# A change to a kernel

A Trainium2 kernel in raw Bass. Each change is traced through the code before it is run; then its result is given, and at the end why.

## The inputs

From the reference program:

~~~python
D_MODEL = 1024
BATCH = 1
SEQ = 256
DEPTH = 1
HEAD_DIM = 64
MOBA_HEADS = 8
MOBA_WIDTH = MOBA_HEADS * HEAD_DIM
MOBA_BLOCK = 256
MOBA_TOPK = 3
MOBA_Q_CHUNK = 16
DIFF_HEADS = 4
DIFF_QK_DIM = HEAD_DIM
DIFF_V_DIM = 2 * HEAD_DIM
DIFF_WIDTH = DIFF_HEADS * DIFF_V_DIM
MIX_WIDTH = MOBA_WIDTH + DIFF_WIDTH
IN_SPLITS = (MOBA_WIDTH, MOBA_WIDTH, MOBA_WIDTH,
             DIFF_HEADS * 2 * DIFF_QK_DIM, DIFF_HEADS * 2 * DIFF_QK_DIM, DIFF_WIDTH)
IN_COLS = sum(IN_SPLITS)
ATTN_Q_BLOCK = 128
ROPE_THETA = 10000.0
EPS = 1e-6
NEG_INF = -1e30
PEER_HEADS = 8
PEER_NKEYS = 128
PEER_EXPERTS = PEER_NKEYS * PEER_NKEYS
PEER_DK = 256
PEER_HALF = PEER_DK // 2
PEER_TOPK = 16
PEER_TOK_CHUNK = 128
DEPTH_2 = 2
N_HEADS = D_MODEL // HEAD_DIM
BRANCH_WIDTH = N_HEADS * HEAD_DIM
N_MIXERS = 2
DILATED_PAIRS = ((128, 1), (512, 4), (2048, 16))
N_DIL_GROUPS = len(DILATED_PAIRS)
T5_BUCKETS = 32
T5_MAX_DISTANCE = 1024
GRID_W = 64
NA_ROWS = 8
NA_COLS = 16
NA_COL_BLOCK = 16
def setup_inputs(seed=0):
    out = dict(first_inputs(seed))
    for name, value in second_inputs(seed + 1).items():
        if name != "x":
            out[name + "_2"] = value
    return out
def setup_inputs(seed=0):
    import zlib
    import numpy as np
    out = dict(_drawn_inputs(seed))
    spreads = {}
    factors = {'attn_norm': 4.313,
     'q_norm_moba': 8.0,
     'k_norm_moba': 8.0,
     'q_norm_diff': 8.0,
     'k_norm_diff': 8.0,
     'lambda_k1': 10.8,
     'lambda_q2': 8.0,
     'lambda_k2': 8.0,
     'moba_out_gain': 8.0,
     'diff_out_gain': 8.0,
     'ffn_norm': 8.0,
     'norm_gain_2': 8.0,
     'a_q_gain_2': 8.0,
     'a_k_gain_2': 8.0,
     't5_bias_2': 8.0,
     'b_q_gain_2': 8.0,
     'b_k_gain_2': 8.0,
     'b_rpb_2': 7.646}
    for name, (base, spread) in spreads.items():
        noise = np.random.default_rng([zlib.crc32(name.encode()), seed]).standard_normal(out[name].shape)
        drawn = base * np.exp(spread * noise) if base else spread * noise
        out[name] = __import__('jax').numpy.asarray(drawn.astype(out[name].dtype))
    for name, factor in factors.items():
        out[name] = (out[name] * factor).astype(out[name].dtype)
    return out
~~~

## The kernel

This version passes the check below. Parts that the changes do not touch are left out, as marked.

~~~python
import math
from contextlib import ExitStack
import numpy as np
import concourse.bass as bass
from concourse import mybir
F32 = mybir.dt.float32
F32R = mybir.dt.float32r
U32 = mybir.dt.uint32
I32 = mybir.dt.int32
ALU = mybir.AluOpType
ACT = mybir.ActivationFunctionType
AX = mybir.AxisListType
P = 128
SEQ = 256
NT = SEQ // P
D = 1024
KD = D // P
HD = 64
# ... lines 19 to 22 left out
NKEYS = 128
HEADS_P = 8
TOPK = 16
SLOTS = HEADS_P * TOPK
FINE = 8
# ... lines 28 to 39 stand in the diff
GRID_W = 64
RPB_C = 31
REL_ROWS = 7
PAD_C = 127
SKEW = 384
RES = 4
RUN = SEQ // RES
# ... lines 47 to 55 left out
def shape_constants():
# ... lines 57 to 62 left out
    half, exact = T5_BUCKETS // 2, T5_BUCKETS // 4
# ... lines 64 to 70 left out
    t, k = np.arange(SEQ), np.arange(SEQ)
    causal = np.where(k[None, :] <= t[:, None], 0, MASKED).astype(f).reshape(NT, P, SEQ).transpose(1, 0, 2)
    qc = (GRID_W - 1) - np.arange(P) % GRID_W
    start = np.clip(qc - 8, 0, GRID_W - 16)
    kc = np.arange(GRID_W)
# ... lines 76 to 82 stand in the diff
        "c_causal": np.ascontiguousarray(causal),
        "c_onehot": onehot,
        "c_band": band,
        "c_near": near,
        "c_iota": np.tile(np.arange(P, dtype=f), (P, 1)),
    }
def laid_out(inputs):
# ... lines 90 to 93 left out
    half = w1.shape[1] // 2
# ... lines 95 to 104 left out
    rows = dup([mq, mq, mk, mk, a["q_norm_diff"][0].reshape(-1), a["k_norm_diff"][0].reshape(-1)] +
# ... lines 106 to 125 left out
COLUMNS = {"attn": 0, "ffn": KD, "mix_a": 2 * KD, "mix_b": 3 * KD, "q_a": 4 * KD, "k_a": 4 * KD + 3,
# ... lines 127 to 129 left out
def wait(eng, sem, value):
    if isinstance(value, int) and value <= 0:
        return
    eng.wait_ge(sem, value)
# ... lines 134 to 184 left out
class Pieces:
    def __init__(self, nc, ctx, name, groups, gated, w_dram, depth=2, raw=None):
        self.groups, self.depth = groups, depth
        self.ring = groups
        self.source = list(range(groups + gated))
        self.cols = [P if g == groups else 3 * P for g in self.source]
        self.raw = raw or [ctx.enter_context(nc.sbuf_tensor(f"{name}_raw{b}", [P, KD, 3 * P], F32)) for b in range(depth)]
        self.landed = [[ctx.enter_context(nc.semaphore(f"{name}_landed{b}_{h}")) for h in range(2)] for b in range(depth)]
        self.name, self.w = name, w_dram
        self.plain_first, self.first_whole = False, False
# ... lines 195 to 197 left out
    def buffer(self, par, j):
        return (self.ring * par + j) % self.depth
# ... lines 200 to 207 left out
    def load(self, sp, q, par, j):
        b = self.buffer(par, j)
        n = self.cols[j] // P
        for h in range(2):
            k = slice(KD // 2 * h, KD // 2 * (h + 1))
            sp.dma_start(self.raw[b][:, k, 0:self.cols[j]].rearrange("p k (n c) -> p k n c", n=n),
                         self.w[q][:, k, 3 * self.source[j]:3 * self.source[j] + n, :]).then_inc(self.landed[b][h], 16)
# ... lines 215 to 223 left out
        split, low = [-4, -3, 0, 1, 5, 6], [-3, -2, 1, 2, 6, 7]
# ... lines 225 to 228 left out
        split, low = [-11, -8, -3, -2], [-10, -7, -2, -1]
# ... lines 230 to 236 left out
        split, low, turn_y = [], [], 3
        sums, norm, turn_qk = [8], 8, [12]
    chunks = groups * NT + (kind == "bias")
# ... lines 240 to 258 left out
def attention_phase(nc, name, pieces, *, n_pairs, kinds, groups, hT, yT, cons, q_gain=None, k_gain=None,
# ... lines 260 to 265 left out
    chunks = qkv[:NT] + ["gate"] + qkv[NT:] if groups > 1 else qkv + ["gate"] * gated
# ... lines 267 to 301 left out
        return sum(len(units[k]) for k in kinds[:max(q, 0)])
# ... lines 303 to 312 left out
        lo, hi = last_step + 1, n_pairs - 2
# ... lines 314 to 325 left out
    with ExitStack() as c:
        def sb(n, s, dt=F32):
            return c.enter_context(nc.sbuf_tensor(f"{name}_{n}", s, dt))
        def ps(n, s):
            return c.enter_context(nc.psum_tensor(f"{name}_{n}", s, F32))
        def sem(n):
            return c.enter_context(nc.semaphore(f"{name}_{n}"))
# ... lines 333 to 339 left out
        ssum, root, hm, na, nb = [sb(n, [P, nr]) for n in ("ssum", "root", "hm", "na", "nb")]
# ... lines 341 to 356 left out
            next_sum, next_hm, next_b = [sb(f"next_{n}", [P, NT]) for n in ("sum", "hm", "b")]
            next_r = after["root"] if "root" in after else sb("next_r", [P, NT])
# ... lines 359 to 371 left out
            second = sb("second", [P, SEQ])
# ... lines 373 to 385 left out
        projected, x_added = sem("projected"), sem("x_added")
# ... lines 387 to 796 left out
        def _(dve):
# ... lines 798 to 857 left out
            def output(q, qb):
# ... lines 859 to 886 left out
                last = dve.tensor_tensor(ona[:].rearrange("p t (j c) -> p t j c", j=2),
# ... lines 888 to 959 left out
                dve.tensor_tensor(first_window(lead["full"], n), first_banks[n].rearrange("p k (i r) -> p k r i", r=RES),
                                  lead["gain"][:, 4 * b:4 * b + 4].unsqueeze(2).unsqueeze(3).broadcast_to([P, 4, RES, P // RES]),
                                  ALU.mult).then_inc(first_full, 1)
# ... lines 963 to 965 left out
                dve.tensor_tensor(first_window(hT[1], n), first_window(lead["full"], n), first_window(hT[0], n).bitcast(F32),
                                  ALU.subtract).then_inc(first_low, 1)
# ... lines 968 to 990 left out
                dve.tensor_tensor(window(after["full"], n), turned_banks[n], after["gain"][:, 4 * b:4 * b + 4].unsqueeze(2).broadcast_to([P, 4, P]),
                                  ALU.mult).then_inc(next_full, 1)
            def next_low(n):
                dve.wait_ge(next_high, n + 1)
                dve.tensor_tensor(window(after["hT"][1], n), window(after["full"], n), window(after["hT"][0], n).bitcast(F32), ALU.subtract)
# ... lines 996 to 1010 left out
def opening_phase(nc, d, sbt, scratch, pieces, gain, whole, staged, zeros, stored, pad_zeroed, late, rows, rows_banded):
    x, ident = sbt["x"], sbt["ident"]
    with ExitStack() as c:
        def sb(n, s, dt=F32):
            return c.enter_context(nc.sbuf_tensor(f"open_{n}", s, dt))
        def sem(n):
            return c.enter_context(nc.semaphore(f"open_{n}"))
        table = sb("table", [3 * N_HEADS, T5_BUCKETS])
# ... lines 1019 to 1030 left out
        sum_ready, root_ready, h_ready, turned = [sem(n) for n in ("sum", "root", "h", "turned")]
# ... lines 1032 to 1063 left out
        def _(pe):
# ... lines 1065 to 1067 left out
            pe.transpose(pst[0:T5_BUCKETS, 0:3 * N_HEADS], table[:], ident[0:48, 0:48]).then_inc(table_turned, 1)
# ... lines 1069 to 1077 left out
        def _(dve):
# ... lines 1079 to 1094 left out
            dve.wait_ge(table_turned, 1)
            dve.tensor_copy(tableT[:], pst[0:T5_BUCKETS, 0:3 * N_HEADS]).then_inc(tableT_ready, 1)
            dve.wait_ge(columns_in, 16)
            for n in range(2 * NT):
                window(n)
# ... lines 1100 to 1123 stand in the diff
    def project(self, pe, n):
        for h in range(2):
            self.half(pe, n, h)
    def gelu(self, act, g, into):
        act.wait_ge(self.projected, 4 * g + 4)
        act.activation(into, self.u[g % 2][:], ACT.Gelu).then_inc(self.taken, 1)
def select_phase(nc, d, hT, hT_at, whole, sbt, raw, landed_q, table, table_at, h_row, chunks, up_in):
    HP = 2 * HEADS_P
    NW = 4
    Q = 8
    GROUPS = P // Q
    BATCH = 4
    BATCHES = GROUPS // BATCH
    COARSE = P // FINE
    PART = SLOTS // 2
    weights, x = d["route"], sbt["x"]
    sparse = table[:, 0].rearrange("p n t -> p (n t)")
    dense = table[:, 1].rearrange("p n t -> p (n t)")
    gathered = [sparse[:, b * D:(b + 1) * D] for b in range(GATHERS)]
    after_ring = sparse[:, GATHERS * D:]
# ... lines 1144 to 1165 stand in the diff
        def sem(n):
            return c.enter_context(nc.semaphore(f"select_{n}"))
        bestv, gate = [sb(n, [P, NT, SLOTS]) for n in ("bestv", "gate")]
        columns_of = sb("columns_of", [P, 4, NT * SLOTS])
        index, (coarse, fine) = [[columns_of[:, 2 * a + b].rearrange("p (t s) -> p t s", t=NT) for b in range(2)] for a in range(2)]
# ... lines 1171 to 1176 stand in the diff
        slots = c.enter_context(nc.psum_tensor("select_slots", [P, NT, 4, P], F32))
# ... lines 1178 to 1205 stand in the diff
            for hp in range(2, HP):
                b = hp % NW
                for h in range(2):
                    k = slice(KD // 2 * h, KD // 2 * (h + 1))
                    pool.wait_ge(w_highs, hp * 2 + (h - 3))
                    pool.tensor_tensor(w_low[b % 2][:, k], raw[b][:, k], w_high[b % 2][:, k].bitcast(F32),
                                       ALU.subtract).then_inc(w_lows, 1)
# ... lines 1213 to 1219 stand in the diff
        def _(pe):
            def queries(hp):
                b = hp % NW
                wait(pe, q_kept, hp - 1)
                if hp == 2:
                    pe.wait_ge(row_low, 2)
                for k in range(KD):
# ... lines 1227 to 1230 left out
                    if k % (KD // 2) == 0:
                        pe.wait_ge(w_lows, hp * 2 + (k // (KD // 2) - 3))
# ... lines 1233 to 1235 left out
            def scores_of(hp):
                b = hp % NW
                pe.wait_ge(q_kept, hp + 1)
                if hp < 2:
                    pe.wait_ge(landed_q[b], 16)
                wait(pe, s_saved, hp - 1)
                for t in range(NT):
                    mm = pe.matmul(sp_[b % 2][:, t * P:(t + 1) * P], qh[b % 2][:, t * P:(t + 1) * P], raw[b][:, KD, :],
                                   start=True, stop=True)
                mm.then_inc(s_ready, 1)
            def columns(t, n, src, ready):
                pe.wait_ge(cols_ready, ready)
                return pe.transpose(slots[:, t, n, :], src[:, t, :], sbt["ident"][:])
# ... lines 1249 to 1259 stand in the diff
                if hp > 0:
                    scores_of(hp - 1)
            scores_of(HP - 1)
            for n in range(BEFORE):
                chunks.project(pe, n)
# ... lines 1265 to 1282 left out
        def _(act):
            def weight_high(hp):
                b = hp % NW
                act.wait_ge(landed_q[b], hp // NW * 16 + 16)
                if hp > 3:
                    act.wait_ge(q_ready, hp - 1)
                for h in range(2):
                    k = slice(KD // 2 * h, KD // 2 * (h + 1))
                    act.activation(w_high[b % 2][:, k], raw[b][:, k], ACT.Copy).then_inc(w_highs, 1)
# ... lines 1292 to 1297 stand in the diff
                    weight_high(hp + 1)
                act.wait_ge(q_ready, hp + 1)
                wait(act, s_ready, hp - 1)
                act.activation(qh[hp % 2], (chunks.u[hp] if hp < 2 else qp[hp % 2])[:, 0:SEQ], ACT.Copy).then_inc(q_kept, 1)
                if hp > 0:
                    save(hp - 1)
            save(HP - 1)
            for g in range(BEFORE // 4):
                chunks.gelu(act, g, dense[:, g * 512:(g + 1) * 512])
# ... lines 1307 to 1312 stand in the diff
                act.activation(table[:, 1, BEFORE:, t], gp[g % 2].rearrange("p q i -> p i q")[:, BEFORE:], ACT.Copy).then_inc(g_kept, 1)
# ... lines 1314 to 1319 stand in the diff
                chunks.gelu(act, g, late_gelu[n % WAITING])
            act.wait_ge(dots_done, 1)
            act.activation(act_u[:], u[:], ACT.Gelu).then_inc(u_ready, 1)
            for g in range(GROUPS):
# ... lines 1324 to 1329 stand in the diff
        def _(dve):
            second_row_low(dve, hT, whole, row_high, row_low)
            def top16(of):
                for r in range(2):
                    for values, left, v, ix in of:
                        dve.max(v(r), left if r else values)
                    dve.drain()
                    for values, left, v, ix in of:
                        dve.max_index(ix(r), v(r), left if r else values)
                        if r == 0:
                            dve.match_replace(left, v(r), values, -3.0e38)
                    dve.drain()
            def halves(t, h):
# ... lines 1343 to 1376 stand in the diff
                dve.drain()
                dve.tensor_copy(expert[:, at], number[:, at]).then_inc(chosen, 1)
            def dots(lo, hi):
                for s in range(lo, hi):
                    b = s % GATHERS
                    dve.wait_ge(gather_in[b], s // GATHERS * 16 + 16)
                    dve.tensor_tensor_reduce(gathered[b], gathered[b], h_row[:], 1.0, 0.0, ALU.mult, ALU.add, u[:, s:s + 1]).then_inc(dotted, 1)
            def digit(t, n, part):
                q, b = slice(n * BATCH * Q, (n + 1) * BATCH * Q), n % 2
                if part < 2:
                    of, base = ((coarse_of[b], COARSE), (fine_of[b], FINE))[part]
                    dve.tensor_tensor(of[:], sbt["iota"][:, 0:base].unsqueeze(1).broadcast_to([P, BATCH * Q, base]),
                                      slotT[:, t, 1 + part, q].unsqueeze(2).broadcast_to([P, BATCH * Q, base]), ALU.is_equal)
# ... lines 1390 to 1393 left out
            def onehots(t, g):
                m = (1 - t) * GROUPS + g
                b, n = m % 2, g // BATCH
                if g % BATCH == 0:
                    dve.drain()
                q = slice(g % BATCH * Q, g % BATCH * Q + Q)
                wait(dve, g_ready, m - 1)
# ... lines 1401 to 1409 stand in the diff
                t = slice(g * Q, (g + 1) * Q)
                dve.wait_ge(g_kept, g + 1)
                dve.tensor_tensor(table[:, 1, 0:BEFORE, t], table[:, 1, 0:BEFORE, t], gp[g % 2].rearrange("p q i -> p i q")[:, 0:BEFORE],
                                  ALU.mult).then_inc(merged, 1)
            def join(g, other):
                rows = dense[:, g * 512:(g + 1) * 512]
# ... lines 1416 to 1445 stand in the diff
                                         v[:, :, 0:1].broadcast_to([P, HEADS_P, TOPK]), ALU.subtract)
            last.then_inc(shifted_ready, 1)
            dve.tensor_scalar(eighth, index[0], 1.0 / FINE, -0.5 + 0.5 / FINE, ALU.mult, ALU.add)
            dve.drain().then_inc(cols_ready, 1)
            dve.tensor_scalar(eighth, eighth, WHOLE, None, ALU.add)
            dve.drain()
            dve.tensor_scalar(coarse, eighth, -WHOLE, None, ALU.add).then_inc(cols_ready, 1)
            dve.drain()
            dve.scalar_tensor_tensor(fine, coarse, -float(FINE), index[0], ALU.mult, ALU.add).then_inc(cols_ready, 1)
# ... lines 1455 to 1460 left out
            for t in range(NT):
                v = gate[:, t, :].rearrange("p (h k) -> p h k", k=TOPK)
                last = dve.tensor_tensor(v, v, ginv[:, t, :].unsqueeze(2).broadcast_to([P, HEADS_P, TOPK]), ALU.mult)
            last.then_inc(cols_ready, 1)
            dots(at, at + DOTS_TURN)
            at += DOTS_TURN
# ... lines 1467 to 1473 stand in the diff
                if g < GROUPS:
                    onehots(1, g)
                if g > 0:
                    merge(g - 1)
                dots(at, at + DOTS_GROUP)
                at += DOTS_GROUP
            first, last = BEFORE // 4, (NKEYS - TAIL) // 4
# ... lines 1481 to 1499 left out
def experts_phase(nc, up, table, hT, x, spare, raw, up_in, sums, ident):
    with ExitStack() as c:
        def sb(n, s, dt=F32):
            return c.enter_context(nc.sbuf_tensor(f"experts_{n}", s, dt))
        def sem(n):
            return c.enter_context(nc.semaphore(f"experts_{n}"))
# ... lines 1506 to 1524 left out
        def _(sp):
            def load(n, b):
                sp.wait_ge(u_low, n - (UP_RING - 1))
                sp.dma_start(raw_u[b], up[n]).then_inc(up_in[b], 16)
# ... lines 1529 to 1532 left out
        def _(pe):
# ... lines 1534 to 1536 left out
            def add(n, b):
# ... lines 1538 to 1568 left out
        def _(dve):
            def low(n, b):
# ... lines 1571 to 1579 left out
            for t in range(NT):
                dve.wait_ge(rows_done, t + 1)
                for h in range(2):
                    dve.tensor_tensor(x[:, t, h * 512:(h + 1) * 512], x[:, t, h * 512:(h + 1) * 512],
                                      acc[:, 2 * t + h, :], ALU.add).then_inc(x_added, 1)
# ... lines 1585 to 1590 left out
def build(nc, d, out):
    ctx = ExitStack()
    with ctx:
        def sb(n, s, dt=F32, c=ctx, side="left"):
            return c.enter_context(nc.sbuf_tensor(n, s, dt, side=side))
        def sem(n):
            return ctx.enter_context(nc.semaphore(n))
        sbt = {"ident": sb("ident", [P, P]), "near": sb("near", [P, GRID_W]),
               "columns": sb("columns", [P, N_COLUMNS]), "x": sb("x", [P, NT, D]), "minus_lam": sb("minus_lam", [P, 1]),
               "sums": sb("sums", [P, NT])}
        hT_at = -(-nc.sbuf_base // 32) * 32
        hT = [sb(f"hT_{n}", [P, KD, SEQ], F32R) for n in ("high", "low")]
        x = sbt["x"]
        scratch = {"rows": nc.dram_tensor("bias_rows", (3 * N_HEADS, SHIFTS, P), F32).ap(),
# ... lines 1605 to 1607 left out
        def output_weights(c, name, w):
            wo = c.enter_context(nc.sbuf_tensor(name, [P, KD, D], F32))
            landed = [c.enter_context(nc.semaphore(f"{name}_{h}")) for h in range(2)]
            def load(sp, part):
                k = slice(2 * part, 2 * part + 2)
                sp.dma_start(wo[:, k, :], w[:, k, :]).then_inc(landed[part // 2], 16)
            return wo, landed, load
        whole = sb("whole", [P, KD, SEQ])
        with ExitStack() as c0:
            sbt["iota"], sbt["root"] = sb("iota", [P, P], c=c0), sb("root", [P, NT], c=c0)
            raw = [sb(f"ring{b}", [P, KD + 1, P], c=c0) for b in range(RING)]
            landed_q = [sem(f"route_landed{b}") for b in range(4)]
            c1 = c0.enter_context(ExitStack())
            plain_u = [c1.enter_context(nc.psum_tensor(f"plain_u{b}", [P, 512], F32)) for b in range(2)]
            def first_queries(pe, full):
                for b in range(2):
                    pe.wait_ge(landed_q[b], 16)
                    for k in range(KD):
                        if b == 0 and k % 4 == 0:
                            pe.wait_ge(full, k // 4 + 1)
                        pe.matmul(plain_u[b][:, 0:P], raw[b][:, k, :], whole[:, k, 0:P], start=k == 0, stop=k == KD - 1,
                                  skip_group_check=True)
            with ExitStack() as c:
                first = {k: sb(k, v, c=c) for k, v in (("cos", [P, NT, HD]), ("sin", [P, NT, HD]), ("causal", [P, NT, SEQ]),
# ... lines 1632 to 1635 left out
                stored, pad_zeroed, late = sem("bias_stored"), sem("pad_zeroed"), sem("late")
                rows, prod = sb("bias_row", [3 * N_HEADS, 2 * SEQ], c=c), sb("lam_prod", [P, 2, HD], c=c)
                lsum, lexp, ldif = [sb(k, [P, n], c=c) for k, n in (("lam_sum", 2), ("lam_exp", 2), ("lam_dif", 1))]
                rows_banded, rows_ready, lsum_ready, lexp_ready = [sem(n) for n in ("rows_banded", "rows_ready", "lam_sums", "lam_exps")]
# ... lines 1640 to 1667 left out
                wo, landed, load_wo = output_weights(c, "wo1", d["wo1"])
                def store_pad(sp):
                    sp.wait_ge(rows_ready, 1)
                    sp.dma_start(scratch["rows"], staged[:]).then_inc(stored, 16)
                    sp.wait_ge(pad_zeroed, 16)
                    sp.dma_start(scratch["pad"][:, :, 48:48 + RPB_C], d["rpb"][:, 4:4 + REL_ROWS, :]).then_inc(stored, 16)
                def finish_first(sp):
                    for b in range(4):
                        sp.dma_start(raw[b][:], d["route"][b]).then_inc(landed_q[b], 16)
                    sp.wait_ge(stored, 32)
                    sp.wait_ge(late, 32)
                attention_phase(nc, "block1", pieces, n_pairs=8, kinds=["causal"] * 4 + ["diff"] * 4, groups=1, hT=whole, yT=yT,
                                cons=sbt, minus_lam=sbt["minus_lam"][:], ahead=store_pad, beside={"vector": scales, "scalar": shifted_rows}, behind=load_wo, finish=finish_first, x=x, wo=wo,
                                wo_landed=landed, fills=FILLS_1, after={"gain": column("ffn", KD), "full": whole, "hT": hT, "root": sbt["root"]},
                                banks={"ot": plain_u[0], "yp": plain_u[1]}, follow=first_queries)
            with ExitStack() as c:
                table_at = -(-nc.sbuf_base // 32) * 32
                table = sb("table", [P, NT, NKEYS, P], c=c)
# ... lines 1686 to 1692 stand in the diff
        for n in sorted(set(nc.free_semaphores).difference(*cleared)):
            ctx.enter_context(nc.semaphore(f"spent_{n}", num=n))
        with ExitStack() as c0:
            raw = [sb(f"mix_raw{b}", [P, KD, 3 * P], c=c0) for b in range(2)]
            pieces = Pieces(nc, c0, "mix_a_w", 3, True, d["wa"], raw=raw)
            handed = c0.enter_context(nc.psum_tensor("handed", [P, 512], F32))
# ... lines 1699 to 1701 left out
            def first_product(pe, full):
                for k in range(KD - 1):
                    if k % 4 == 0:
                        pe.wait_ge(full, k // 4 + 1)
                        pe.wait_ge(pieces_b.landed[0][k // 4], 16)
# ... lines 1707 to 1710 left out
            with ExitStack() as c:
                yT = sb("yT2", [P, KD, SEQ], c=c)
                wo, landed, load_wo = output_weights(c, "woa", d["woa"])
# ... lines 1714 to 1718 left out
                bias = {"tile": [sb(f"bias_a{j}", [P, 2 * SKEW], c=c) for j in range(2)]}
                table = scratch["rows"].tensor
                head = SHIFTS * P
                def load_a(eng, p, j, sem_):
                    for a in range(2):
                        half = bias["tile"][j][a * RUN:(a + 1) * RUN]
                        wide = bass.AP(tensor=table, offset=a * P, ap=[[head, N_HEADS], [1, RUN], [P, SHIFTS - 1], [1, RUN]])
                        eng.dma_start(half[:, 0:SKEW].rearrange("p (m c) -> p m c", c=RUN), wide[p * 2 + j]).then_inc(sem_, 16)
                        for g in range(1, 3):
                            at = SKEW + (g - 1) * P + (1 - a) * RUN
                            own = bass.AP(tensor=table, offset=g * N_HEADS * head + (RES - 1) * P,
# ... lines 1730 to 1736 left out
            with ExitStack() as c:
                yT = sb("yT3", [P, KD, SEQ], c=c)
                wo, landed, load_wo = output_weights(c, "wob", d["wob"])
                pieces_b.gate_buffer(nc, c)
                bias = {k: [sb(f"bias_b{k}{j}", [P, SKEW], c=c) for j in range(2)] for k in ("raw", "tile")}
# ... lines 1742 to 1763 left out
~~~

## The check

Each version is built for the chip and then run in the instruction-level simulator with its race detector on. The run must end, and the outputs must be finite and agree with the reference within bounds. A version can fail by a data race, a semaphore race, a deadlock, NaN or inf, wrong values, a read of memory that it has not written, or a refusal by the build. The simulator fills memory that was never written with NaN and refuses most reads of bytes that still belong to an earlier tile.

## Change 1, to the kernel above

~~~diff
--- before.py
+++ after.py
@@ -28,12 +28,15 @@
 RING = 6
 FIRST_FREE = 4
 UP_RING = 4
-GATHERS = 10
+GATHERS = 12
 BEFORE = 48
 BESIDE = 32
 TAIL = 8
 WAITING = BESIDE // 4
-DOTS_FIRST, DOTS_HALVES, DOTS_PAIRS, DOTS_INDEX, DOTS_TURN, DOTS_GROUP = 6, 2, 3, 4, 2, 2
+DOTS_FIRST, DOTS_HALVES, DOTS_INDEX, DOTS_TURN, DOTS_GROUP = 4, 1, 3, 2, 2
+RECTANGLES = ((0, 0, 1, 16), (16, 1, 4, 8), (40, 4, 8, 4), (56, 8, 16, 1))
+PAIRS = 64
+BY_SCALAR = (0, 1, 2, 5, 8, 11, 14)
 DILATIONS = ((128, 1), (512, 4), (2048, 16))
 N_HEADS = 16
 T5_BUCKETS = 32
@@ -76,7 +79,11 @@
     near = np.where((kc[None] >= start[:, None]) & (kc[None] < start[:, None] + 16), 0, MASKED).astype(f)
     def by_token(v):
         return np.ascontiguousarray(v.reshape(NT, P, HD).transpose(1, 0, 2)).astype(f)
+    starts = [at + i * width for at, lo, hi, width in RECTANGLES for i in range(hi - lo)]
+    masks = sum((width - 1) << (4 * j) for at, lo, hi, width in RECTANGLES for j in range(at // 8, (at + (hi - lo) * width) // 8))
     return {
+        "c_starts": np.tile(np.array(starts + [1], f), (P, 1)),
+        "c_masks": np.full((P, 1), masks, np.uint32),
         "c_ident": np.eye(P, dtype=f),
         "c_cos": by_token(np.concatenate([cos, cos], 1)),
         "c_sin": by_token(np.concatenate([-sin, sin], 1)),
@@ -1100,24 +1107,34 @@
             dve.wait_ge(rows_ps, 1)
             dve.tensor_tensor(rows[:], psr[0:3 * N_HEADS, :], band[:], ALU.add).then_inc(rows_banded, 1)
 class Chunks:
-    def __init__(self, nc, ctx, u, down, h, raw):
-        self.u, self.down, self.h, self.raw = u, down, h, raw
+    def __init__(self, nc, ctx, u, down, h, raw, early):
+        self.u, self.down, self.h, self.raw, self.early = u, down, h, raw, early
         self.landed = [ctx.enter_context(nc.semaphore(f"down_landed{b}")) for b in range(RING)]
+        self.landed_early = [ctx.enter_context(nc.semaphore(f"down_early{b}")) for b in range(GATHERS)]
         self.projected = ctx.enter_context(nc.semaphore("down_projected"))
         self.taken = ctx.enter_context(nc.semaphore("down_taken"))
     def buffer(self, n):
-        return (n + FIRST_FREE) % RING
+        return (n - GATHERS + FIRST_FREE) % RING
+    def last_in(self, b):
+        return max(n for n in range(GATHERS, NKEYS) if self.buffer(n) == b)
     def load(self, sp, n):
-        b = self.buffer(n)
-        sp.dma_start(self.raw[b][:, 0:KD, :], self.down[n]).then_inc(self.landed[b], 16)
+        if n < GATHERS:
+            sp.dma_start(self.early[n], self.down[n]).then_inc(self.landed_early[n], 16)
+        else:
+            b = self.buffer(n)
+            sp.dma_start(self.raw[b][:, 0:KD, :], self.down[n]).then_inc(self.landed[b], 16)
     def half(self, pe, n, h):
-        b, g, i = self.buffer(n), n // 4, n % 4
+        g, i = n // 4, n % 4
+        rows = self.early[n] if n < GATHERS else self.raw[self.buffer(n)]
         if h == 0:
-            pe.wait_ge(self.landed[b], (n // RING + 1) * 16)
+            if n < GATHERS:
+                pe.wait_ge(self.landed_early[n], 16)
+            else:
+                pe.wait_ge(self.landed[self.buffer(n)], ((n - GATHERS) // RING + 1) * 16)
             if i == 0:
                 wait(pe, self.taken, g - 1)
         for k in range(KD // 2 * h, KD // 2 * (h + 1)):
-            mm = pe.matmul(self.u[g % 2][:, i * P:(i + 1) * P], self.raw[b][:, k, :], self.h[:, k, P:SEQ], start=k == 0,
+            mm = pe.matmul(self.u[g % 2][:, i * P:(i + 1) * P], rows[:, k, :], self.h[:, k, P:SEQ], start=k == 0,
                            stop=k == KD - 1, skip_group_check=True)
         if h == 1:
             mm.then_inc(self.projected, 1)
@@ -1144,22 +1161,25 @@
     w_high, w_low = [[nc.alloc_sbuf_tensor_at(f"select_{n}{b}", [P, KD, P], F32R, offset=table_at + 4 * D * (GATHERS + 2 * i + b))
                       for b in range(2)] for i, n in enumerate(("w_high", "w_low"))]
     late_gelu = [after_ring[:, b * 512:(b + 1) * 512] for b in range(WAITING)]
-    match, picked = [after_ring[:, 4 * D + n * D:4 * D + (n + 1) * D].rearrange("p (s k) -> p s k", k=TOPK) for n in range(2)]
     tail_gelu = [h_row[:, b * 512:(b + 1) * 512] for b in range(2)]
     last_rows = dense[:, 96 * P:]
     saved = last_rows.rearrange("p (a t) -> p a t", a=HP)
     topv = dense[:, 92 * P:96 * P].rearrange("p (t a k) -> p t a k", t=NT, a=HP)
     topu = dense[:, 88 * P:92 * P].bitcast(U32).rearrange("p (t a k) -> p t a k", t=NT, a=HP)
     topi = dense[:, 84 * P:88 * P].rearrange("p (t a k) -> p t a k", t=NT, a=HP)
-    gain_row = dense[:, 72 * P:80 * P]
-    cand, crest = [dense[:, (64 + 4 * n) * P:(68 + 4 * n) * P].rearrange("p (i a b) -> p i a b", i=2, a=TOPK) for n in range(2)]
-    rest, eighth = [dense[:, (60 + 2 * n) * P:(62 + 2 * n) * P].rearrange("p (i c) -> p i c", i=2) for n in range(2)]
+    qh = [dense[:, (80 + 2 * b) * P:(82 + 2 * b) * P] for b in range(2)]
+    match, picked = [dense[:, n * P:(n + 8) * P].rearrange("p (s k) -> p s k", k=TOPK) for n in (48, 72)]
+    step = dense[:, 70 * P:70 * P + PART].rearrange("p (i k) -> p i k", k=TOPK)
+    cand, crest = [dense[:, (66 + 2 * n) * P:(68 + 2 * n) * P].rearrange("p (i c) -> p i c", c=PAIRS) for n in range(2)]
+    rest = dense[:, 64 * P:66 * P].rearrange("p (i c) -> p i c", i=2)
+    eighth = dense[:, 62 * P:64 * P].rearrange("p (i c) -> p i c", i=2)
+    masks, low = [dense[:, 61 * P + n * PART:61 * P + (n + 1) * PART].bitcast(U32) for n in range(2)]
     pos = dense[:, 58 * P:60 * P].bitcast(U32).rearrange("p (t s) -> p t s", t=NT)
-    number, partf = dense[:, 57 * P:58 * P], dense[:, 56 * P:56 * P + PART]
-    digits = dense[:, 56 * P + PART:57 * P].bitcast(U32)
-    qh = [dense[:, (80 + 2 * b) * P:(82 + 2 * b) * P] for b in range(2)]
+    number = dense[:, 57 * P:58 * P]
+    posf, secondf = [dense[:, 56 * P + n * PART:56 * P + (n + 1) * PART] for n in range(2)]
     a_one, a_two = [[nc.alloc_sbuf_tensor_at(f"select_{n}{b}", [P, Q, P], F32, offset=hT_at + 4 * D * (2 * i + b))[:]
                      for b in range(2)] for i, n in enumerate(("a_one", "a_two"))]
+    a_two = a_two + [whole[:, :, 0:P]]
     with ExitStack() as c:
         def sb(n, s, dt=F32):
             return c.enter_context(nc.sbuf_tensor(f"select_{n}", s, dt))
@@ -1171,6 +1191,7 @@
         slotT = columns_of[:].rearrange("p n c -> p (n c)").rearrange("p (t n c) -> p t n c", t=NT, n=4)
         gsum, ginv = [sb(n, [P, NT, HEADS_P]) for n in ("gsum", "ginv")]
         expert = sb("expert", [P, SLOTS], U32)
+        starts, mask_word = sb("starts", [P, TOPK + 1]), sb("mask_word", [P, 1], U32)
         u, act_u = sb("u", [P, SLOTS]), sb("act_u", [P, SLOTS])
         coarse_of, fine_of = [[sb(f"{n}{b}", [P, BATCH * Q, w]) for b in range(2)] for n, w in (("coarse_of", COARSE), ("fine_of", FINE))]
         four = c.enter_context(nc.psum_tensor("select_four", [P, 4, 512], F32))
@@ -1178,28 +1199,34 @@
         qp, sp_ = [[four[:, 2 * n + b, :] for b in range(2)] for n in range(2)]
         gp = [four[:, 2 * b:2 * b + 2, :].rearrange("p a (q i) -> p (a q) i", i=P) for b in range(2)]
         q_ready, q_kept, s_ready, s_saved, w_highs, w_lows = [sem(n) for n in ("q", "q_kept", "s", "s_saved", "w_highs", "w_lows")]
-        row_high, row_low, gain_in = sem("row_high"), sem("row_low"), sem("gain_in")
+        row_high, row_low, gain_in, starts_in, masks_in = [sem(n) for n in ("row_high", "row_low", "gain_in", "starts_in", "masks_in")]
         shifted_ready, gate_exp, cols_ready, cols_turned = [sem(n) for n in ("shifted", "gate_exp", "cols", "cols_turned")]
         chosen, dotted, dots_done, u_ready = [sem(n) for n in ("chosen", "dotted", "dots_done", "u_ready")]
         gather_in = [sem(f"gather_in{b}") for b in range(GATHERS)]
-        a_one_ready, a_two_ready, g_ready, g_kept, merged, freed = [sem(n) for n in ("a_one", "a_two", "g", "g_kept", "merged", "freed")]
+        a_one_ready, two_by_act, two_by_dve, slots_kept = [sem(n) for n in ("a_one", "two_by_act", "two_by_dve", "slots_kept")]
+        g_ready, g_kept, merged, freed = [sem(n) for n in ("g", "g_kept", "merged", "freed")]
+        by_scalar = [m for m in range(2 * GROUPS) if m < GROUPS or m - GROUPS in BY_SCALAR]
+        by_vector = [m for m in range(2 * GROUPS) if m not in by_scalar]
         block = c.enter_context(nc.Block())
         @block.sync
         def _(sp):
-            for n in range(RING - FIRST_FREE):
-                chunks.load(sp, n)
-            sp.dma_start(gain_row, d["ffn_row"].broadcast_to([P, D])).then_inc(gain_in, 16)
+            sp.dma_start(h_row[:], d["ffn_row"].broadcast_to([P, D])).then_inc(gain_in, 16)
+            sp.dma_start(starts[:], d["c_starts"]).then_inc(starts_in, 16)
+            sp.dma_start(mask_word[:], d["c_masks"]).then_inc(masks_in, 16)
             for hp in range(NW, HP):
                 sp.wait_ge(s_ready, hp - NW + 1)
                 sp.dma_start(raw[hp % NW][:], weights[hp]).then_inc(landed_q[hp % NW], 16)
-            for n in range(RING - FIRST_FREE, NKEYS):
-                if n < RING:
+                chunks.load(sp, hp - NW)
+            for n in range(GATHERS, NKEYS):
+                if n < GATHERS + RING - FIRST_FREE:
+                    pass
+                elif n < GATHERS + RING:
                     sp.wait_ge(s_ready, HP - NW + chunks.buffer(n) + 1)
                 else:
                     sp.wait_ge(chunks.projected, n - RING + 1)
                 chunks.load(sp, n)
             for n in range(UP_RING):
-                sp.wait_ge(chunks.projected, NKEYS - RING + n + 1)
+                sp.wait_ge(chunks.projected, chunks.last_in(n) + 1)
                 sp.dma_start(raw[n][:, 0:KD, :].rearrange("p k c -> p (k c)"), d["up"][n]).then_inc(up_in[n], 16)
         @block.gpsimd
         def _(pool):
@@ -1213,7 +1240,10 @@
             for s in range(SLOTS):
                 if s % PART == 0:
                     pool.wait_ge(chosen, s // PART + 1)
-                wait(pool, dotted, s - GATHERS + 1)
+                if s < GATHERS:
+                    pool.wait_ge(chunks.projected, s + 1)
+                else:
+                    pool.wait_ge(dotted, s - GATHERS + 1)
                 pool.indirect_dma_start(gathered[s % GATHERS], None, d["down_rows"],
                                         bass.IndirectOffsetOnAxis(ap=expert[:, s:s + 1], axis=0)).then_inc(gather_in[s % GATHERS], 16)
         @block.tensor
@@ -1249,11 +1279,14 @@
             def spread(t, g):
                 m = t * GROUPS + g
                 pe.wait_ge(a_one_ready, m + 1)
-                pe.wait_ge(a_two_ready, m + 1)
+                if m in by_scalar:
+                    pe.wait_ge(two_by_act, by_scalar.index(m) + 1)
+                else:
+                    pe.wait_ge(two_by_dve, by_vector.index(m) + 1)
                 wait(pe, g_kept, m - 1)
                 wait(pe, merged, min(m - 1, GROUPS))
                 for q in range(Q):
-                    mm = pe.matmul(gp[m % 2][:, q, :], a_two[m % 2][:, q, :], a_one[m % 2][:, q, :], start=True, stop=True)
+                    mm = pe.matmul(gp[m % 2][:, q, :], a_two[m % 3][:, q, :], a_one[m % 2][:, q, :], start=True, stop=True)
                 mm.then_inc(g_ready, 1)
             for hp in range(HP):
                 queries(hp)
@@ -1292,6 +1325,13 @@
             def save(hp):
                 act.wait_ge(s_ready, hp + 1)
                 act.activation(saved[:, hp, :], sp_[hp % 2][:, 0:SEQ], ACT.Copy).then_inc(s_saved, 1)
+            def equal(m):
+                t, g = 1 - m // GROUPS, m % GROUPS
+                wait(act, g_ready, m - 2)
+                for q in range(Q):
+                    act.activation(a_two[m % 3][:, q, :], sbt["iota"][:], ACT.Square, bias=slotT[:, t, 0, g * Q + q:g * Q + q + 1],
+                                   scale=-1.0)
+                act.activation(a_two[m % 3], a_two[m % 3], ACT.Relu, bias=starts[:, TOPK:TOPK + 1], scale=-1.0).then_inc(two_by_act, 1)
             second_row_high(act, hT, whole, row_high)
             for hp in range(HP):
                 if 2 <= hp + 1 < HP:
@@ -1307,6 +1347,10 @@
             act.wait_ge(shifted_ready, 1)
             act.activation(gate[:], gate[:], ACT.Exp).then_inc(gate_exp, 1)
             late = BEFORE // 4
+            act.wait_ge(starts_in, 16)
+            act.wait_ge(slots_kept, 1)
+            for m in range(3):
+                equal(m)
             for g in range(GROUPS):
                 t = slice(g * Q, (g + 1) * Q)
                 act.wait_ge(g_ready, g + 1)
@@ -1314,6 +1358,10 @@
                 if (g + 1) * (BESIDE // GROUPS) // 4 > g * (BESIDE // GROUPS) // 4:
                     chunks.gelu(act, late, late_gelu[late - BEFORE // 4])
                     late += 1
+                if g + 3 < GROUPS:
+                    equal(g + 3)
+            for m in range(GROUPS, GROUPS + 3):
+                equal(m)
             for g in range(late, (NKEYS - TAIL) // 4):
                 n = g - BEFORE // 4
                 wait(act, freed, n - WAITING + 1)
@@ -1324,6 +1372,8 @@
                 m = GROUPS + g
                 act.wait_ge(g_ready, m + 1)
                 act.activation(table[:, 0, :, g * Q:(g + 1) * Q], gp[m % 2].rearrange("p q i -> p i q"), ACT.Copy).then_inc(g_kept, 1)
+                if m + 3 in by_scalar:
+                    equal(m + 3)
                 if g % 8 == 7:
                     chunks.gelu(act, (NKEYS - TAIL) // 4 + g // 8, tail_gelu[g // 8])
         @block.vector
@@ -1343,34 +1393,46 @@
                 dve.wait_ge(s_saved, 2 * h + 2)
                 top16([(saved[:, hp, t * P:(t + 1) * P], rest[:, hp % 2, :], lambda r, hp=hp: topv[:, t, hp, 8 * r:8 * r + 8],
                         lambda r, hp=hp: topu[:, t, hp, 8 * r:8 * r + 8]) for hp in (2 * h, 2 * h + 1)])
-            def pairs(t, h):
-                for i in range(2):
-                    dve.tensor_tensor(cand[:, i], topv[:, t, (h + i) * 2, :].unsqueeze(2).broadcast_to([P, TOPK, TOPK]),
-                                      topv[:, t, (h + i) * 2 + 1, :].unsqueeze(1).broadcast_to([P, TOPK, TOPK]), ALU.add)
+            def pairs(t, n):
+                first, second = [topv[:, t, n * HEADS_P + half:(n + 1) * HEADS_P:2, :] for half in range(2)]
+                four = HEADS_P // 2
+                for at, lo, hi, width in RECTANGLES:
+                    shape = [P, four, hi - lo, width]
+                    dve.tensor_tensor(cand[:, :, at:at + (hi - lo) * width].rearrange("p i (a b) -> p i a b", b=width),
+                                      first[:, :, lo:hi].unsqueeze(3).broadcast_to(shape),
+                                      second[:, :, 0:width].unsqueeze(2).broadcast_to(shape), ALU.add)
                 dve.drain()
-                top16([(cand[:, i].rearrange("p a b -> p (a b)"), crest[:, i].rearrange("p a b -> p (a b)"),
-                        lambda r, at=(h + i) * TOPK: bestv[:, t, at + 8 * r:at + 8 * r + 8],
-                        lambda r, at=(h + i) * TOPK: pos[:, t, at + 8 * r:at + 8 * r + 8]) for i in range(2)])
+                top16([(cand[:, i], crest[:, i], lambda r, at=(n * four + i) * TOPK: bestv[:, t, at + 8 * r:at + 8 * r + 8],
+                        lambda r, at=(n * four + i) * TOPK: pos[:, t, at + 8 * r:at + 8 * r + 8]) for i in range(four)])
             def indices(t, n):
                 at, heads = slice(n * PART, (n + 1) * PART), slice(n * HEADS_P, (n + 1) * HEADS_P)
-                dve.tensor_copy(topi[:, t, heads, :], topu[:, t, heads, :])
-                for half in (1, 0):
-                    if half == 1:
-                        dve.tensor_scalar(digits, pos[:, t, at], TOPK - 1, None, ALU.bitwise_and)
-                    else:
-                        dve.tensor_scalar(digits, pos[:, t, at], 4, None, ALU.logical_shift_right)
-                    dve.drain()
-                    dve.tensor_copy(partf, digits)
-                    dve.drain()
-                    dve.tensor_tensor(match, partf.unsqueeze(2).broadcast_to([P, PART, TOPK]),
-                                      sbt["iota"][:, 0:TOPK].unsqueeze(1).broadcast_to([P, PART, TOPK]), ALU.is_equal)
-                    dve.drain()
-                    own = topi[:, t, n * HEADS_P + half:(n + 1) * HEADS_P:2, :]
-                    dve.tensor_tensor(picked.rearrange("p (h k) a -> p h k a", k=TOPK), match.rearrange("p (h k) a -> p h k a", k=TOPK),
-                                      own.unsqueeze(2).broadcast_to([P, HEADS_P // 2, TOPK, TOPK]), ALU.mult)
+                first, second = [topi[:, t, n * HEADS_P + half:(n + 1) * HEADS_P:2, :] for half in range(2)]
+                by_head = [v.rearrange("p (h k) a -> p h k a", k=TOPK) for v in (match, picked)]
+                shape = [P, HEADS_P // 2, TOPK, TOPK]
+                def pick(half, of):
+                    dve.tensor_tensor(by_head[1], by_head[0], of.unsqueeze(2).broadcast_to(shape), ALU.mult)
                     dve.drain()
                     dve.tensor_reduce(index[half][:, t, at], picked, AX.X, ALU.add)
-                    dve.drain()
+                dve.tensor_copy(topi[:, t, heads, :], topu[:, t, heads, :])
+                dve.tensor_copy(posf, pos[:, t, at])
+                dve.tensor_scalar(masks, pos[:, t, at], 1, 28, ALU.logical_shift_right, ALU.bitwise_and)
+                dve.tensor_scalar(low, pos[:, t, at], 15, None, ALU.bitwise_and)
+                dve.drain()
+                dve.tensor_copy(step[:, :, 0:1], first[:, :, 0:1])
+                dve.tensor_tensor(step[:, :, 1:], first[:, :, 1:], first[:, :, 0:TOPK - 1], ALU.subtract)
+                dve.tensor_tensor(masks, mask_word[:].broadcast_to([P, PART]), masks, ALU.logical_shift_right)
+                dve.tensor_tensor(match, posf.unsqueeze(2).broadcast_to([P, PART, TOPK]),
+                                  starts[:, 0:TOPK].unsqueeze(1).broadcast_to([P, PART, TOPK]), ALU.is_ge)
+                dve.drain()
+                dve.tensor_tensor(low, low, masks, ALU.bitwise_and)
+                pick(0, step)
+                dve.tensor_copy(secondf, low)
+                dve.drain()
+                dve.tensor_tensor(match, secondf.unsqueeze(2).broadcast_to([P, PART, TOPK]),
+                                  sbt["iota"][:, 0:TOPK].unsqueeze(1).broadcast_to([P, PART, TOPK]), ALU.is_equal)
+                dve.drain()
+                pick(1, second)
+                dve.drain()
             def choose(n):
                 at = slice(n * PART, (n + 1) * PART)
                 dve.scalar_tensor_tensor(number[:, at], index[0][:, 0, at], float(NKEYS), index[1][:, 0, at], ALU.mult, ALU.add)
@@ -1401,9 +1463,10 @@
                 dve.tensor_tensor(a_one[b].rearrange("p q (h l) -> p q h l", l=FINE),
                                   coarse_of[n % 2][:, q].unsqueeze(3).broadcast_to([P, Q, COARSE, FINE]),
                                   fine_of[n % 2][:, q].unsqueeze(2).broadcast_to([P, Q, COARSE, FINE]), ALU.mult).then_inc(a_one_ready, 1)
-                dve.tensor_tensor(a_two[b], sbt["iota"][:].unsqueeze(1).broadcast_to([P, Q, P]),
-                                  slotT[:, t, 0, g * Q:g * Q + Q].unsqueeze(2).broadcast_to([P, Q, P]),
-                                  ALU.is_equal).then_inc(a_two_ready, 1)
+                if m in by_vector:
+                    dve.tensor_tensor(a_two[m % 3], sbt["iota"][:].unsqueeze(1).broadcast_to([P, Q, P]),
+                                      slotT[:, t, 0, g * Q:g * Q + Q].unsqueeze(2).broadcast_to([P, Q, P]),
+                                      ALU.is_equal).then_inc(two_by_dve, 1)
                 if g % BATCH < 3 and n + 1 < BATCHES:
                     digit(t, n + 1, g % BATCH)
             def merge(g):
@@ -1416,30 +1479,27 @@
                 dve.wait_ge(g_kept, GROUPS)
                 dve.wait_ge(chunks.taken, g + 1)
                 dve.tensor_tensor(rows, rows, other, ALU.mult).then_inc(freed, 1)
-            for h in range(0, HEADS_P, 2):
-                halves(0, h)
-                halves(0, h + 1)
-                pairs(0, h)
-                if h % 4 == 2:
-                    indices(0, h // 4)
-                    choose(h // 4)
             dve.wait_ge(gain_in, 16)
-            dve.scalar_tensor_tensor(h_row[:], x[:, 0, :], sbt["root"][:, 0:1], gain_row, ALU.mult, ALU.mult)
-            dve.drain()
+            dve.scalar_tensor_tensor(h_row[:], x[:, 0, :], sbt["root"][:, 0:1], h_row[:], ALU.mult, ALU.mult)
+            dve.wait_ge(starts_in, 16)
+            dve.wait_ge(masks_in, 16)
+            for n in range(2):
+                for h in range(4 * n, 4 * n + 4):
+                    halves(0, h)
+                pairs(0, n)
+                indices(0, n)
+                choose(n)
             at = DOTS_FIRST
             dots(0, at)
-            for h in range(0, HEADS_P, 2):
-                for i in range(2):
-                    halves(1, h + i)
+            for n in range(2):
+                for h in range(4 * n, 4 * n + 4):
+                    halves(1, h)
                     dots(at, at + DOTS_HALVES)
                     at += DOTS_HALVES
-                pairs(1, h)
-                dots(at, at + DOTS_PAIRS)
-                at += DOTS_PAIRS
-                if h % 4 == 2:
-                    indices(1, h // 4)
-                    dots(at, at + DOTS_INDEX)
-                    at += DOTS_INDEX
+                pairs(1, n)
+                indices(1, n)
+                dots(at, at + DOTS_INDEX)
+                at += DOTS_INDEX
             for t in range(NT):
                 v = bestv[:, t, :].rearrange("p (h k) -> p h k", k=TOPK)
                 last = dve.tensor_tensor(gate[:, t, :].rearrange("p (h k) -> p h k", k=TOPK), v,
@@ -1467,7 +1527,7 @@
             dve.wait_ge(cols_turned, 2)
             dve.tensor_copy(slotT[:, 1], slots[:, 1])
             dve.tensor_copy(slotT[:, 0, 0:3], slots[:, 0, 0:3])
-            dve.drain()
+            dve.drain().then_inc(slots_kept, 1)
             for part in range(3):
                 digit(1, 0, part)
             for g in range(GROUPS + 1):
@@ -1686,7 +1746,8 @@
                 h_row = sb("h_row", [P, D], c=c)
                 up_in = [sem(f"up_in{b}") for b in range(UP_RING)]
                 with ExitStack() as c2:
-                    chunks = Chunks(nc, c2, plain_u, d["downT"], whole, raw)
+                    early = [table[:, 0].rearrange("p n t -> p (n t)")[:, b * D:(b + 1) * D].rearrange("p (k e) -> p k e", k=KD) for b in range(GATHERS)]
+                    chunks = Chunks(nc, c2, plain_u, d["downT"], whole, raw, early)
                     select_phase(nc, d, hT, hT_at, whole, sbt, raw, landed_q, table, table_at, h_row, chunks, up_in)
                 c1.close()
                 cleared = experts_phase(nc, d["up"], table, hT, x, whole, raw, up_in, sbt["sums"], sbt["ident"])
~~~

### Trace

1. The diff, in order.
 - Constants: `GATHERS` 10 to 12, smaller dot counts, `RECTANGLES`, `PAIRS`, `BY_SCALAR`.
 - `shape_constants`: adds `c_starts` and `c_masks`.
 - `Chunks`: the first 12 chunks land in `early` with `landed_early`; `buffer` is shifted and `last_in` is new.
 - `select_phase` views: `match`, `picked`, `step`, `cand`, `crest`, `masks`, `low`, `posf`, `secondf` sit in `dense`; `a_two` gains `whole[:, :, 0:P]`.
 - New tiles `starts`, `mask_word`; new semaphores `two_by_act`, `two_by_dve`, `slots_kept`, `starts_in`, `masks_in`.
 - Sync: gain goes into `h_row`; loads are reordered. Pool: the first gathers wait on `projected`.
 - PE `spread`: split wait and `a_two[m % 3]`.
 - ACT: `equal(m)` and its calls.
 - DVE: `pairs`, `indices`, `onehots` and the main order. Build: the `early` views.

2. Constants. The rectangles cover 16+24+16+8 = 64 positions. Starts are 0; 16, 24, 32; 40, 44, 48, 52; 56..63: 16 values, plus a 1, giving `[P, 17]`. Can a top-16 pair fall outside? Pair (a, b) needs (a+1)(b+1) <= 16: row 1 needs b<8, row 2 b<5, row 3 b<4, row 4 b<3, rows 5 to 7 b<2, rows from 8 only b=0. All are covered. Nibbles: j 0,1 = 15; j 2..4 = 7; j 5,6 = 3; j 7 = 0; the word fits uint32.

3. Decode. `(pos >> 1) & 28` is 4*(pos // 8). At pos 37 the shift is 16, the nibble 7, and `low` = 5&7 = 5, which is 37-32. At pos 63 the nibble is 0, giving 0. The first digit sums `step` over starts <= pos, which telescopes to `first[a]`. Values are right.

4. Views in `dense`, in units of P: `match` 48..56, `posf`/`secondf` 56..57, `number` 57, `pos` 58..60, `masks`/`low` 61..62, `eighth` 62..64, `rest` 64..66, `cand` 66..68, `crest` 68..70, `step` 70..70.5, `picked` 72..80, `qh` 80..84, then `topi`, `topu`, `topv`, `saved`. None overlap. ACT's early gelu fills 0..48 only. ACT's copy into `table[:, 1, BEFORE:, t]` comes after `g_ready`, hence after these uses.

5. `sparse` is 128*128 = 16 D wide. Gather slots take 0..11, `w_high` and `w_low` 12..15, `late_gelu` 8*512 = 4 D from 12 D. It fits exactly. `late_gelu` is written after the BEFORE projections, which PE issues after all `queries`, so the weights are dead.

6. Chunk loads. hp 4..15 load n = 0..11. n=12, 13 use ring 4, 5 with no wait; these are free at first. n=14..17 use rings 0..3 and wait `s_ready` 13..16, the final users of those rings. n=18 waits `projected` 13, so chunk 12 in ring 4 is done. n=127 waits 122, chunk 121, ring 5. `landed` for n=18 is (6//6+1)*16 = 32, the ring's second load. `last_in(0..3)` is 122..125, so waits are 123..126. Correct.

7. Gathers. Could gather 0 overwrite an unread early chunk? `pool.wait_ge(chunks.projected, s + 1)` closes it, as that increment is attached to the matmul. For s=12, `dotted >= 1` frees slot 0; `chosen` 2 precedes all dots, so there is no cycle. Dots run 4, then 8*1, then 2*3, reaching 18 instead of 42; how part of the remainder is spent is in left-out lines.

8. `h_row`: gain is loaded, then one elementwise in-place operation follows `gain_in`. The dropped drain is replaced by many drains in `halves` before `dots`.

9. DVE hazards in `indices`. `posf`, `masks`, `low`, `topi` are written, then drained. `step`, `masks`, `match` are written, then drained. `low` is written, and `pick` holds a drain before `secondf` copies it. The second `match` comes after a drain, and `picked` is rewritten after drains. Each read after write has a drain. `mask_word` and `starts` are awaited by DVE first. In `pairs` a drain stands before `top16`.

10. One-hots by count. `by_scalar` is 0..15, 16, 17, 18, 21, 24, 27, 30. ACT issues 0, 1, 2, then 3..15, 16..18, then 21 at g=2, 24 at g=5, 27, 30. The order matches `index(m) + 1`. `equal(m)` waits `g_ready >= m-2`, so spread m-3, the last reader of `a_two[m % 3]`, is done. DVE's m=19 waits 18, past the 17 needed. `equal(g+3)` waits g+1, already met, so there is no cycle. PE can read `whole[:, :, P:SEQ]` for chunks while the third buffer takes columns 0:P: disjoint.

11. Inside `equal`. Eight instructions write `act.activation(a_two[m % 3][:, q, :], sbt["iota"][:], ACT.Square, ...)`. The next ACT instruction is `act.activation(a_two[m % 3], a_two[m % 3], ACT.Relu, ...)`, which reads all eight slices. Arithmetic: 1-(slot-iota)^2 clipped at 0 is the one-hot. Is the read ordered after the writes? Between the q=7 Square and the Relu there is no drain, no semaphore and no wait; only queue order. The Trainium skill's page "VectorE: DVE Perf Modes" says a same-engine read after write needs a semaphore. It measured stale values, with a ScalarE accumulator output used as the next operation's scale among the cases. FIFO order on ScalarE is issue and start order, not landed writes.

12. Could something else order it? The only `then_inc` is on the Relu itself, and the wait on `g_ready` stands before the Squares. q=0..6 have later instructions behind them, but q=7 is adjacent. This kernel puts `dve.drain()` at every such place on DVE. The printed ACT lines have no other pair where one ACT write is read by the next ACT instruction, so nothing printed shows the pattern being accepted. It occurs on every `equal`, first at m=0.

13. Bias operands: `slotT[:, t, 0, i:i+1]` is `[P, 1]`, written before `slots_kept`, whose increment sits on a drain. Legal and ordered.

14. Space: `starts` and `mask_word` add 72 bytes; about 18 more semaphores are taken. Neither total can be formed from the printed lines.

15. Weighing. Values, ring counts, overlays and the split waits hold. The unordered read in step 11 is present on every schedule and would be reported at m=0, before any output. What stays open is whether the detector treats adjacent ACT instructions as pipelined. The forecast is a data race on `a_two[0]` between the last Square and the Relu.

Verdict before the run: it fails with a data race (chance of passing: 37 in 100).

### Result

The version failed with a data race.

~~~text
RaceCondition: Single-core race (core 0)
READ(select_a_two0_1993) without proper synchronization with prior op WRITE(select_a_two0_1993) which is Activation instruction #226, but this READ is only synchronized with Activation instructions through #225.
Prior Instruction I-5050 : ACT Activation wait:S[select_slots_kept]>=1 out=[dt.float32@select_a_two0_1993_set:[[1024, 128], [1, 128]]] in=[dt.float32@iota_set:[[128, 128], [1, 128]], dt.float32@select_columns_of_set+512:[[1024, 128], [1, 1]], -1, 0] func=ActivationFunctionType.Square 
Current Instruction I-5058 : ACT Activation out=[dt.float32@select_a_two0_1993_set:[[1024, 128], [1, 1024]]] in=[dt.float32@select_a_two0_1993_set:[[1024, 128], [1, 1024]], dt.float32@select_starts_set+16:[[17, 128], [1, 1]], -1, 0] func=ActivationFunctionType.Relu  update:S[select_two_by_act]++1
~~~

## Trying a fix

Step 11 found this. I-5050 is the q=0 Square (#226) of `equal(0)`, I-5058 the Relu reading all of `select_a_two0_1993` while synchronized only through #225. Thus all eight Squares are unordered, not only q=7. One drain before the Relu covers every `equal(m)`.

~~~diff
--- before.py
+++ after.py
@@ -1332,4 +1332,5 @@
                     act.activation(a_two[m % 3][:, q, :], sbt["iota"][:], ACT.Square, bias=slotT[:, t, 0, g * Q + q:g * Q + q + 1],
                                    scale=-1.0)
+                act.drain()
                 act.activation(a_two[m % 3], a_two[m % 3], ACT.Relu, bias=starts[:, TOPK:TOPK + 1], scale=-1.0).then_inc(two_by_act, 1)
             second_row_high(act, hT, whole, row_high)
~~~

The drain finishes the eight Squares before the Relu reads or overwrites their slices, and `two_by_act` still counts one completed Relu per `equal`. No semaphore, count or buffer is added, so no wait cycle arises. The printed code shows drains only on the vector engine. The stop at m=0 may have hidden a later fault in the three-buffer rotation, the gathers or the values, though their recounted waits hold. Chance of passing: 85 in 100.

The patched version stopped with an error in the simulator.

~~~text
RuntimeError: Attempt to update semaphore #217 mix_b_bias_in0 but it's being used by a software dma
~~~

### A second try, on top of the first

The first race is gone; `mix_b_bias_in0` now shows a fault that it hid. The message says that #217 is still used by a software DMA, but names no earlier owner. That is likely a `gather_in`: `pool.indirect_dma_start` increments them. They are freed with the selection scope, and the `spent_` loop reserves only free numbers absent from `cleared`, so cleared gather numbers return. The change adds 12 `landed_early`, two `gather_in` and four other semaphores, 18 in all, which shifts the numbering. This repair keeps software-DMA numbers from later owners, cleared or not. Recording the numbers taken by `gather_in` and reserving them in the `spent_` loop leaves all numbering before that point unchanged. `stored`, `pad_zeroed` and `late` already live in the outer context, so they need no such reservation.

~~~diff
--- before.py
+++ after.py
@@ -1203,5 +1203,7 @@
         shifted_ready, gate_exp, cols_ready, cols_turned = [sem(n) for n in ("shifted", "gate_exp", "cols", "cols_turned")]
         chosen, dotted, dots_done, u_ready = [sem(n) for n in ("chosen", "dotted", "dots_done", "u_ready")]
+        free_before = set(nc.free_semaphores)
         gather_in = [sem(f"gather_in{b}") for b in range(GATHERS)]
+        chunks.by_software = free_before.difference(nc.free_semaphores)
         a_one_ready, two_by_act, two_by_dve, slots_kept = [sem(n) for n in ("a_one", "two_by_act", "two_by_dve", "slots_kept")]
         g_ready, g_kept, merged, freed = [sem(n) for n in ("g", "g_kept", "merged", "freed")]
@@ -1753,5 +1755,5 @@
                 c1.close()
                 cleared = experts_phase(nc, d["up"], table, hT, x, whole, raw, up_in, sbt["sums"], sbt["ident"])
-        for n in sorted(set(nc.free_semaphores).difference(*cleared)):
+        for n in sorted(set(nc.free_semaphores).difference(set().union(*cleared) - chunks.by_software)):
             ctx.enter_context(nc.semaphore(f"spent_{n}", num=n))
         with ExitStack() as c0:
~~~

The twelve gather numbers stay reserved to the end of the kernel, so no later phase can update them. The phases before the loop keep their numbers and have run. The risk is the total: up to 12 fewer numbers remain for the mixers. The kernel before change 1 likely left its ten unused there, which makes room plausible. An unprinted software DMA on #217, or wrong values, could still show. Chance of passing: 72 in 100.

The patched version passed the check.

The drain cures the race and also orders the Relu behind all earlier ScalarE work. The passing run, not made on a chip, shows that reserving the gather numbers suffices: they return to the pool when the selection scope ends, and the `spent_` loop now takes them before the mixers. It does not show that #217 was among them, since the reservation also changes which numbers the mixers draw. That #217 was a gather number stays a guess resting on left-out lines, as does the claim that the earlier ten were left unused. "No later phase can update them" is too strong: `experts_phase` runs before the `spent_` loop. No run tested the reservation alone.

## Why change 1 failed

Two rules decide the case. The first is the checker's: on ScalarE, a read needs a prior write by the same engine to be synchronized, and queue order does not count. Before the change one `dve.tensor_tensor(..., ALU.is_equal)` made each `a_two` in a single instruction, so no second pass read it back. The PSUM page says a drain waits until the engine is fully idle, so `act.drain()` supplies the order.

The second is read from the one message of the run after the drain: the simulator refuses a sync-engine DMA's update of a semaphore that it still holds as used by a software DMA, even when the number has a new owner. Numbers in `cleared` go back to the mixers. Which earlier semaphore owned the number is not printed; a `gather_in` is likely. Before the change, the smaller numbering met no such owner.

Harm of the race on a chip is unclear. The VectorE page measured stale same-engine reads, including a ScalarE accumulator output used as the next `scale`, but not this tensor-to-tensor pair. The Relu reaches slice 7 only after 896 columns per partition, so the timing may be kind.

The trace in hindsight. The forecast of a data race was right, and step 11 decided it. Step 15 is too narrow where it places the race "between the last Square and the Relu": that pair is unordered too, but the message names the first Square. Step 12's stress on q=7 being adjacent has the same flaw, since the checker accepts none of the eight on queue order. The doubt left in step 15 is settled for the checker only.

Recounts hold: 16 starts, 18 dots against 42, `last_in` 122 to 125, 72 bytes, 18 semaphores. Step 12's claim of a `dve.drain()` "at every such place" is too wide: the printed `next_low` reads `after["full"]`, which the vector engine wrote, behind `dve.wait_ge(next_high, n + 1)` and not a drain, and other places are left out.

Step 14 counted the new semaphores but asked only whether they fit, not who owned a number before. The race hid that second fault, and only the run with the drain showed it. The patched version passed.

To carry over. When work moved to ScalarE becomes a two-pass computation in place, look for a drain or a completion wait between the pass that writes the buffer and the one that reads it, and count every write of the first pass as unsynchronized, not only the last. When a change adds semaphores, ask also which later phase inherits the numbers that a software DMA used.
